# A change to a kernel

A Trainium2 kernel in raw Bass. Each change is traced through the code before it is run; then its result is given, and at the end why.

## The inputs

From the reference program:

~~~python
D_MODEL = 1024
BATCH = 1
SEQ = 1024
DEPTH = 2
PE_DIM = 256
HEAD_DIM = 64
ROPE_THETA = 10000.0
ATT_WIDTH = 3 * D_MODEL // 8
ATT_HEADS = ATT_WIDTH // HEAD_DIM
Q_RANK = D_MODEL // 4
IDX_HEADS = 8
IDX_DIM = 64
TOPK_MAX = 256
Q_BLOCK = 128
RWKV_WIDTH = 3 * D_MODEL // 8
RWKV_HEADS = RWKV_WIDTH // HEAD_DIM
DECAY_RANK = 64
ICLR_RANK = 64
GATE_RANK = 128
GN_EPS = 64e-5
POOL_WINDOWS = (2, 4, 8, 16)
POOL_WIDTH = D_MODEL - ATT_WIDTH - RWKV_WIDTH
POOL_GROUP = POOL_WIDTH // len(POOL_WINDOWS)
A_SIZES = (Q_RANK, HEAD_DIM, HEAD_DIM, IDX_DIM, IDX_HEADS)
B_SIZES = (RWKV_WIDTH, RWKV_WIDTH, RWKV_WIDTH, DECAY_RANK, ICLR_RANK, GATE_RANK)
A_COLS = sum(A_SIZES)
B_COLS = sum(B_SIZES)
N_IN = A_COLS + B_COLS + POOL_WIDTH
MIX_WIDTH = ATT_WIDTH + RWKV_WIDTH + POOL_WIDTH
D_FF = 4 * D_MODEL
ALPHA = (2 * DEPTH) ** 0.25
BETA = (8 * DEPTH) ** -0.25
LN_EPS = 1e-5
RMS_EPS = 1e-6
kernel_name = 'hymba_dsa_rwkv7_pool_deepnorm'
~~~

The reference program's inputs, by name, type and shape:

~~~text
x: float32 [1, 1024, 1024]
p: float32 [2, 1, 1024, 256]
positions: int32 [1, 1024]
ln_emb_g: float32 [1024]
ln_emb_b: float32 [1024]
w_in: float32 [2, 1024, 2120]
w_uq: float32 [2, 256, 384]
w_uqi: float32 [2, 256, 512]
attn_norm_g: float32 [2, 384]
rwkv_mu: float32 [2, 1408]
rwkv_w0: float32 [2, 384]
rwkv_w2: float32 [2, 64, 384]
rwkv_a0: float32 [2, 384]
rwkv_a2: float32 [2, 64, 384]
rwkv_g2: float32 [2, 128, 384]
rwkv_k_k: float32 [2, 384]
rwkv_k_a: float32 [2, 384]
rwkv_r_k: float32 [2, 6, 64]
rwkv_lnx_g: float32 [2, 384]
rwkv_lnx_b: float32 [2, 384]
pool_w: float32 [2, 4, 64, 64]
pool_scale: float32 [2, 256]
w_out: float32 [2, 1024, 1024]
ln1_g: float32 [2, 1024]
ln1_b: float32 [2, 1024]
mlp_w1: float32 [2, 1024, 4096]
mlp_w2: float32 [2, 4096, 1024]
pe_proj: float32 [2, 256, 1024]
pe_gate: float32 [2, 1024, 1024]
pe_gate_b: float32 [2, 1024]
ln2_g: float32 [2, 1024]
ln2_b: float32 [2, 1024]
~~~

## The kernel

This version passes the check below. Parts that the changes do not touch are left out, as marked.

~~~python
from contextlib import ExitStack
import numpy as np
import concourse.bass as bass
from concourse import mybir
F32 = mybir.dt.float32
F32R = mybir.dt.float32r
I32 = mybir.dt.int32
ALU = mybir.AluOpType
ACT = mybir.ActivationFunctionType
ds = bass.ds
P = 128
DM = 1024
S = 1024
DEPTH = 2
KT = DM // P
HALF = 512
# ... lines 17 to 27 left out
FB = 8
# ... lines 29 to 41 left out
ZW = 18
# ... lines 43 to 45 left out
B_OF = {WA: BW, GL: BG, **{R0 + i: BR + i for i in range(3)}, **{K0 + i: BK + i for i in range(3)},
# ... lines 47 to 49 left out
for _name, _w in (("mu", 11), ("w0", 3), ("a0", 3), ("kk", 3), ("ka", 3), ("rk", 3), ("lg", 3), ("lb", 3),
                  ("ag", 3), ("ps", 2), ("l1g", 8), ("l1b", 8), ("gb", 8), ("l2g", 8), ("l2b", 8)):
# ... lines 52 to 63 left out
GAP = 2
N_F = 2 * FT
N_WOUT, N_GATE, N_MLP = KT, KT + GAP, FB * N_F
W_LAYER = ZW + N_WOUT + N_GATE + N_MLP
MLP0 = ZW + N_WOUT + N_GATE
# ... lines 69 to 87 left out
def mix_plan():
    z = [("z", i, hf) for i in range(ZW) for hf in range(2)]
# ... lines 90 to 97 left out
    def whole_blocks():
        return [i for i in range(ZW) if ("z", i, 1) in z[:at]]
# ... lines 100 to 112 left out
    plan += z[at:] + attention_items(NB - 1) + [("shift", i, 0) for i in range(shifted, ZW)] + [("rms", 0, 0)]
# ... lines 114 to 129 left out
def trunk(nc, xT, pT, pos, w_in, w_uq, w_lr, w_pool, w_out, w_gate, w_pe, w_1, w_2, par, emb, con1, con2, out):
    cs_dram = nc.dram_tensor("cs_scratch", (2, P, S), F32, kind="Internal").ap()
    with ExitStack() as ctx:
        def sb(name, shape, scope=ctx, dt=F32):
            return scope.enter_context(nc.sbuf_tensor(name, shape, dt))
        def sem(name):
            return ctx.enter_context(nc.semaphore(name))
# ... lines 137 to 142 left out
        def par_col(name, i):
            return PAR[:, PCOL[name] + i:PCOL[name] + i + 1]
        ident, block_ones, mean_ones, causal = cc("ident"), cc("block"), cc("mean"), cc("causal")
        ff = ExitStack()
        XH = sb("XH", [P, KT, S], ff, F32R)
        XL = sb("XL", [P, KT, S], ff, F32R)
# ... lines 149 to 157 left out
        PZ = sb("PZ", [P, 2, S])
        BZ = sb("BZ", [P, 11, S])
# ... lines 160 to 171 left out
        PT = sb("PT", [P, 2, NB, P], m)
# ... lines 173 to 183 left out
        SHT = sb("SHT", [P, 2, POOL_HALO + HALF], m)
# ... lines 185 to 218 left out
        VS = BZ[:, BW, 0:3 * P].rearrange("p (a b) -> p a b", a=3)
        NS = BZ[:, BW, 3 * P:6 * P].rearrange("p (c a b) -> p c a b", c=2, a=3)
        GT = AM[:, 0:3, 2, :]
        MT = AM[:, 3:6, 2, :]
        loop.close()
        post = ExitStack()
        G1 = sb("G1", [P, 3, S], post)
        G4 = sb("G4", [P, 3, S], post)
        G2 = sb("G2", [P, 2, 3, NB // 2, 2], post)
        G3 = KK
        post.close()
        m.close()
        m = ExitStack()
# ... lines 232 to 243 stand in the diff
        m.close()
        banks = [ctx.enter_context(nc.psum_tensor(f"bank{i}", [P, HALF], F32)) for i in range(4)]
        wide1 = ctx.enter_context(nc.psum_tensor("wide1", [P, 2 * HALF], F32))
        wide2 = ctx.enter_context(nc.psum_tensor("wide2", [P, 2 * HALF], F32))
        BK_ = [banks[0][:, :], banks[1][:, :], banks[2][:, :], banks[3][:, :], wide1[:, 0:HALF], wide1[:, HALF:],
               wide2[:, 0:HALF], wide2[:, HALF:]]
        WIDE = [wide1, wide2]
        NARROW = [BK_[2], BK_[3]]
        w_landed = [sem(f"w_landed{i}") for i in range(RING)]
        w_used = sem("w_used")
        tables_landed, uqi_landed, uq_landed = sem("tables_landed"), sem("uqi_landed"), sem("uq_landed")
        par_landed, dup_landed, rwkv_landed, pe_landed = (
            sem(n) for n in ("par_landed", "dup_landed", "rwkv_landed", "pe_landed"))
        x_landed = [sem(f"x_landed{i}") for i in range(2)]
        pos_landed, con_landed, cs_stored, out_stored = (
            sem(n) for n in ("pos_landed", "con_landed", "cs_stored", "out_stored"))
        met = sem("met")
        passed = sem("passed")
        MEETS = 4
# ... lines 263 to 268 stand in the diff
        wide_uses, narrow_uses = ([], []), []
        for kind, b, h in plan:
            if kind in ("lg", "s", "pt"):
                wide_uses[h % 2].append((kind, b, h))
            elif kind == "rms":
                for c in range(3):
                    wide_uses[c % 2].append(("o", c))
            elif kind in ("vt", "iq", "q") or (kind == "pv" and h == 0):
                narrow_uses.append((kind, b))
        zbank = [Bank(sem(f"z_full{i}"), sem(f"z_free{i}"), list(range(ZW))) for i in range(2)]
        wide = [Bank(sem(f"wide_full{i}"), sem(f"wide_free{i}"), wide_uses[i]) for i in range(2)]
        narrow = Bank(sem("narrow_full"), sem("narrow_free"), narrow_uses, [("pv", b) for b in range(NB)])
        kik_done, relu_used, topk_done, bias_ready = (
            sem(n) for n in ("kik_done", "relu_used", "topk_done", "bias_ready"))
        max_ready, probs_ready, pv_done, sumsq_ready, rms_std, rms_done = (
            sem(n) for n in ("max_ready", "probs_ready", "pv_done", "sumsq_ready", "rms_std", "rms_done"))
# ... lines 285 to 291 left out
        prep = [Bank(sem(f"prep_full{i}"), sem(f"prep_free{i}"), prep_uses[i]) for i in range(4)]
        prep_no = {u: n % 2 for n, u in enumerate(prep_seq)}
        tanh_done, key_sq, key_norm = (sem(n) for n in ("tanh_done", "key_sq", "key_norm"))
# ... lines 295 to 305 left out
        rb = [Bank(sem(f"rw_full{i}"), sem(f"rw_free{i}"), loop_uses[i]) for i in range(8)]
        bank_of_head = [4, 5, 6, 7, 0, 1]
        px_ones, exps_ready, v_staged, tilde_ready, masked, decay_used, inv_ready = (
            sem(n) for n in ("px_ones", "exps_ready", "v_staged", "tilde_ready", "masked", "decay_used", "inv_ready"))
# ... lines 310 to 315 left out
        post_full, post_vector, post_scalar = (sem(n) for n in ("post_full", "post_vector", "post_scalar"))
        y_rstd = sem("y_rstd")
        y_sq, y_scaled, y_affine, bonus_in, bonus_half = (
            sem(n) for n in ("y_sq", "y_scaled", "y_affine", "bonus_in", "bonus_half"))
# ... lines 320 to 327 left out
        D_USES = (N_WOUT + KT + FB * N_DENSE) // 2
        d_full = [sem(f"d_full{i}") for i in range(4)]
        d_free = [sem(f"d_free{i}") for i in range(4)]
        pe_full = [sem(f"pe_full{i}") for i in range(4)]
        pe_free = [sem(f"pe_free{i}") for i in range(4)]
        gate_ready, relu_h, square_ready, high_ready, low_ready, w_high = (
            sem(n) for n in ("gate_ready", "relu_h", "square_ready", "high_ready", "low_ready", "w_high"))
        w_low, high_x, low_x = sem("w_low"), sem("high_x"), sem("low_x")
        m_high, m_low = sem("m_high"), sem("m_low")
        N_SPLIT = N_WOUT + KT + FB * N_F
        def split_seq(i):
            return i - ZW - (GAP if i >= MLP0 else 0)
        def last_tile(i):
            if i < MLP0:
                return i - ZW
            j = i - MLP0
            return N_WOUT + KT + (j if j < FT else FT + 2 * (j - FT) + 1)
        mixed = [A3[:, i, :] for i in range(3)] + [BZ[:, BR + i, :] for i in range(3)] + [PZ[:, i, :] for i in range(2)]
        block = ctx.enter_context(nc.Block())
        def hs(hf):
            return slice(hf * HALF, (hf + 1) * HALF)
        def meet(e, L, n):
            e.drain().then_inc(met, 1)
            e.wait_ge(met, met_value(L, n))
            settle(e)
        def settle(e):
            e.sem_inc(passed, 1)
# ... lines 355 to 361 left out
        def _(e):
# ... lines 363 to 365 left out
            for hf in range(2):
                e.dma_start(Y[:, :, hs(hf)], xT[:, :, hs(hf)]).then_inc(x_landed[hf], 16)
            def weight_block(L, i):
                e.wait_ge(w_used, L * W_LAYER + (i + 1))
                if i < ZW:
                    src = w_in[ds(L, 1), i]
                elif i < ZW + N_WOUT:
                    src = w_out[ds(L, 1), i - ZW]
                else:
                    src = w_gate[ds(L, 1), i - ZW - N_WOUT]
                e.dma_start(WR[:, i % RING, :, :], src[0]).then_inc(w_landed[i % RING], 16)
            with e.Fori(0, DEPTH) as L:
# ... lines 378 to 386 left out
                for hf in range(2):
                    e.wait_ge(kik_done, L * 2 + (hf + 1))
                    e.dma_start(A3[HD:P, 2, hs(hf)], A3[0:HD, 2, hs(hf)]).then_inc(dup_landed, 16)
                    e.dma_start(IK2[0:HD, hs(hf)], IK2[HD:P, hs(hf)]).then_inc(dup_landed, 16)
# ... lines 391 to 393 left out
                for i in range(6, ZW + RING):
# ... lines 395 to 401 left out
                settle(e)
                for i in range(ZW + RING, MLP0 - GAP):
                    weight_block(L, i)
                    if i == ZW + N_WOUT + 1:
                        e.wait_ge(d_full[3], L * D_USES + N_WOUT // 2)
                        settle(e)
                        e.dma_start(PE_IN[:, :, :], pT[ds(L, 1)][0]).then_inc(pe_landed, 16)
                        e.dma_start(PEW[:, :, :, :], w_pe[ds(L, 1)][0]).then_inc(pe_landed, 16)
# ... lines 410 to 414 left out
                         .then_inc(w_landed[i % RING], 16)
            e.wait_ge(ln_out, 16 * (1 + 2 * DEPTH))
            e.dma_start(out, X[:, :, :]).then_inc(out_stored, 16)
            e.wait_ge(out_stored, 16)
        @block.tensor
        def _(e):
            def layer_norm(u, landed=None):
                for hf in range(2):
                    if landed:
                        e.wait_ge(landed[hf], 16)
                    for kt in range(KT):
                        mm = e.matmul(BK_[4 + hf], mean_ones, Y[:, kt, hs(hf)], start=kt == 0, stop=kt == KT - 1)
# ... lines 427 to 435 stand in the diff
                e.sem_inc(b.free, 1)
            for s in d_free + pe_free:
                e.sem_inc(s, 1)
            e.sem_inc(relu_used, 2)
            e.wait_ge(con_landed, 32)
            layer_norm(0, x_landed)
            e.drain().then_inc(met, 1)
            def ring_wait(L, i):
                e.wait_ge(w_landed[i % RING], L * landed_per_layer(i % RING) + landed_before(i))
            def z_half(L, i, hf):
                if hf == 0:
                    ring_wait(L, i)
# ... lines 448 to 450 left out
                for kt in range(KT):
                    if i == 0:
                        e.wait_ge(ln_out, L * 32 + (hf * KT + kt + 1))
                    mm = e.matmul(BK_[hf], WR[:, i % RING, kt, :], X[:, kt, hs(hf)], start=kt == 0, stop=kt == KT - 1)
# ... lines 455 to 464 left out
            def logits(L, b, h):
# ... lines 466 to 469 left out
                for c in range(0, n, HALF):
                    c1 = min(n, c + HALF)
# ... lines 472 to 474 left out
            def attention(L, what, b, h):
                n, w, lo = (b + 1) * P, h % 2, HD * (h % 2)
                if what == "s":
# ... lines 478 to 480 left out
                    for c in range(0, n, HALF):
                        c1 = min(n, c + HALF)
# ... lines 483 to 499 left out
            def rwkv_tile(T):
                def free(bank, use):
                    e.wait_ge(rb[bank].free, rb[bank].before(T, use))
                for bank, use, src, ready in ((0, "tA", None, 1), (1, "tV", VS, 0), (2, "tB", BH, 4), (3, "tK", KH, 5)):
                    if ready:
                        e.wait_ge(tilde_ready, T * N_TILDE + ready)
# ... lines 506 to 508 left out
                    for p in range(NP):
                        mm = e.transpose(BK_[bank][:, p * P:(p + 1) * P], AR[:, p, 0, :] if src is None else src[:, p, :],
# ... lines 511 to 580 left out
                for c in range(2):
                    bank, use, lo = 6 + c, f"M{c}", CH * c
                    free(bank, use)
                    settle(e)
# ... lines 585 to 601 left out
                def chain(c):
# ... lines 603 to 605 left out
                    for g in range(2):
                        free(g, ("SE", "SO")[g] + str(c))
                        settle(e)
# ... lines 609 to 634 left out
            def head_sums(bank, squares, hf):
                for i in range(NP):
                    for t in range(NB // 2):
                        c, q = (i * (NB // 2) + t) * 2, hf * HALF + t * P
# ... lines 639 to 647 left out
            with e.Fori(0, DEPTH) as L:
# ... lines 649 to 683 left out
                for what, i in prep_seq:
# ... lines 685 to 688 left out
                    for hf in range(2):
                        b = prep[2 * n + hf]
                        e.wait_ge(b.free, b.before(L, (what, i)))
                        if what in "wa":
                            mm = e.matmul(BK_[2 * n + hf], LWA[:, "wa".index(what), i, :], BZ[:, BW, hs(hf)],
# ... lines 694 to 700 left out
                        else:
                            mm = e.matmul(BK_[2 * n + hf], PW[:, i, :], PZ[:, i, hs(hf)], start=True, stop=True)
# ... lines 703 to 708 left out
                for n, (what, i) in enumerate(post_seq):
                    for hf in range(2):
                        if n >= 4:
                            post_read(e, L, post_seq[n - 4], hf)
                        if what == "var":
                            e.wait_ge(y_sq, L * 6 + (2 * (NP - 1) + hf + 1))
                            mm = head_sums(post_bank((what, i), hf), G1, hf)
                        elif what == "spread":
                            e.wait_ge(y_rstd, L + 1)
                            mm = head_spread(post_bank((what, i), hf), G2, i, hf)
                        else:
                            if what == "bonus":
                                e.wait_ge(bonus_in, L * 3 + (i + 1))
                            w, x = {"mean": (block_ones, LP[:, i, hs(hf)]), "bonus": (block_ones, G3[:, i, hs(hf)]),
                                    "gate": (LG[:, i, :], BZ[:, BG, hs(hf)])}[what]
# ... lines 724 to 733 stand in the diff
                            if ready:
                                ready(kt, hf)
                            w, q = ws(kt), hs(hf)
                            e.matmul(BK_[b], WH[:, s, w, :], high[:, kt, q], start=kt == 0, stop=False)
                            e.matmul(BK_[b], WH[:, s, w, :], low[:, kt, q], start=False, stop=False)
                            mm = e.matmul(BK_[b], WL[:, s, w, :], high[:, kt, q], start=False, stop=kt == kts - 1)
                        mm.then_inc(d_full[b], 1)
                for mt in range(KT):
                    dense(mt, ZW + mt, lambda kt: kt, MH, ML,
                          ready=(lambda kt, hf: e.wait_ge(m_low, L * KT + (kt + 1)) if hf == 0 else None)
                          if mt == 0 else None)
                for b in range(4):
# ... lines 746 to 762 stand in the diff
                        dense(N_WOUT + KT + j, MLP0 + j, lambda kt: kt, XH, XL, f=f)
                    for n in range(KT):
                        dense(N_WOUT + KT + FT + n, MLP0 + FT + n // 2, lambda kt: n % 2 * FT + kt, HH, HL, FT, f,
                              (lambda kt, hf: e.wait_ge(low_ready, L * (2 * FT * FB) + f * (2 * FT) + (2 * kt + hf + 1)))
                              if n == 0 else None)
                for b in range(4):
                    e.wait_ge(d_free[b], L * D_USES + (D_USES + 1))
                layer_norm(L * 2 + 2)
# ... lines 771 to 798 stand in the diff
                    e.activation(BZ[:, 4 + j, :], BZ[:, 7 - j, :], ACT.Sin, scale=cc("sgn", 1) if j else 1.0)\
                     .then_inc(cos_ready, 1)
                for j in range(2):
                    e.wait_ge(cos_ready, j + 1)
                    e.dma_start(cs_dram[j], BZ[:, 4 + j, :]).then_inc(cs_stored, 16)
            layer_norm(0, lambda kt: EMB[:, kt:kt + 1], lambda kt: EMB[:, KT + kt:KT + kt + 1], X, between=tables)
            e.wait_ge(cs_stored, 32)
            meet(e, 0, -1)
            def attention(L, what, b, h):
                n, w, seq = (b + 1) * P, h % 2, b * NH + h
                if what == "s":
                    e.wait_ge(max_ready, L * (NB * NH) + (seq + 1))
                    e.activation(PB[:, w, 0:n], PB[:, w, 0:n], ACT.Exp, bias=NM[:, b, h:h + 1],
                                 scale=HD ** -0.5, accum_out=SM[:, b, h:h + 1]).then_inc(probs_ready, 1)
                else:
# ... lines 814 to 816 left out
                    e.activation(PT[:, w, 0:b + 1, :], WIDE[w][:, 0:n].rearrange("p (k q) -> p k q", q=P),
                                 ACT.Copy).then_inc(wide[w].free, 1)
            def exps(t):
                sl = slice(t * P, (t + 1) * P) if isinstance(t, int) else ds(t * P, P)
# ... lines 821 to 824 left out
                e.activation(VS, BZ[:, BV:BV + 3, sl], ACT.Copy).then_inc(v_staged, 1)
            def rwkv_tile(T, t, more):
                sl = slice(t * P, (t + 1) * P) if isinstance(t, int) else ds(t * P, P)
                def copy(bank, use, dst, src):
                    e.wait_ge(rb[bank].full, rb[bank].written(T, use))
                    e.activation(dst, src, ACT.Copy).then_inc(rb[bank].free, 1)
# ... lines 831 to 848 left out
                for g in range(2):
                    po = HD * g
                    e.wait_ge(rb[(3, 5)[g]].full, rb[(3, 5)[g]].written(T, ("YE", "YO")[g]))
                    e.activation(LP[po:po + HD, :, sl], BK_[(3, 5)[g]][po:po + HD, 0:3 * P]
                                 .rearrange("p (a t) -> p a t", a=3), ACT.Copy).then_inc(rb[(3, 5)[g]].free, 1)
            with e.Fori(0, DEPTH) as L:
                for kind, b, h in plan:
                    if kind == "z" and b not in (KIK, KIKSW):
                        if b in (CQ0, CQ1):
                            dst = A3[:, b - CQ0, :]
                        elif b == VAIW:
                            dst = PT[:, 0, :, :].rearrange("p k q -> p (k q)")
                        elif b in (PZ0, PZ1):
                            dst = PZ[:, b - PZ0, :]
                        else:
                            dst = BZ[:, B_OF[b], :]
# ... lines 865 to 868 left out
                        e.activation(dst[:, hs(h)], BK_[h], ACT.Copy).then_inc(zbank[h].free, 1)
# ... lines 870 to 876 left out
                    elif kind == "rms":
# ... lines 878 to 881 left out
                        for c in range(3):
                            w = c % 2
                            e.wait_ge(wide[w].full, wide[w].written(L, ("o", c)))
                            e.activation(A3[:, c, :], WIDE[w][:, :], ACT.Copy, scale=par_col("ag", c))\
                             .then_inc(wide[w].free, 1)
                meet(e, L, 0)
                for i in range(NP):
                    for hf in range(2):
                        e.activation(T1[:, i, hs(hf)], BZ[:, BK + i, hs(hf)], ACT.Square, scale=par_col("kk", i))\
                         .then_inc(key_sq, 1)
                e.activation(BZ[0:HD, BW, :], BZ[0:HD, BW, :], ACT.Tanh).then_inc(tanh_done, 1)
                for what, i in prep_seq:
# ... lines 894 to 896 left out
                    for hf in range(2):
# ... lines 898 to 900 left out
                        if what == "w":
                            ins = e.activation(LP[:, i, hs(hf)], ps, ACT.Sigmoid, bias=par_col("w0", i))
                        elif what == "a":
                            ins = e.activation(KA[:, i, hs(hf)], ps, ACT.Sigmoid, bias=par_col("a0", i))
# ... lines 905 to 907 left out
                        else:
                            ins = e.activation(PZ[:, i, hs(hf)], ps, ACT.Copy, scale=par_col("ps", i))
# ... lines 910 to 916 left out
                for i in range(NP):
                    for hf in range(2):
                        post_read(e, L, ("mean", i), hf)
                        e.activation(G1[:, i, hs(hf)], LP[:, i, hs(hf)], ACT.Square).then_inc(y_sq, 1)
                    e.activation(G3[:, i, :], BZ[:, BR + i, :], ACT.Copy, scale=par_col("rk", i))\
# ... lines 922 to 927 left out
                for i in range(NP):
                    e.wait_ge(y_scaled, L * 3 + (i + 1))
                    e.activation(LP[:, i, :], LP[:, i, :], ACT.Identity, bias=par_col("lb", i),
                                 scale=par_col("lg", i)).then_inc(y_affine, 1)
                meet(e, L, 2)
                def split_high(L, i, f=0):
                    e.wait_ge(w_landed[i % RING], L * landed_per_layer(i % RING) + f * (16 * N_F // RING)
                              + landed_before(i))
                    if i >= MLP0 + 2:
                        n = last_tile(i - 2)
                        e.wait_ge(d_full[2 * (n % 2) + 1], L * D_USES + f * (N_DENSE // 2) + (n // 2 + 1))
                    elif i >= MLP0:
                        n = N_WOUT + KT - 2 + (i - MLP0)
                        e.wait_ge(d_full[2 * (n % 2) + 1], L * D_USES + f * (N_DENSE // 2) + (n // 2 + 1))
                    elif i >= ZW + 2:
                        n = last_tile(i - 2)
                        e.wait_ge(d_full[2 * (n % 2) + 1], L * D_USES + (n // 2 + 1))
                    e.activation(WH[:, split_seq(i) % 2, :, :], WR[:, i % RING, :, :], ACT.Copy).then_inc(w_high, 1)
                split_high(L, ZW)
                for kt in range(KT):
# ... lines 948 to 957 stand in the diff
                        e.wait_ge(d_full[b], L * D_USES + ((N_WOUT + mt) // 2 + 1))
                        e.activation(RB[:, b, :], BK_[b], ACT.Sigmoid, bias=par_col("gb", mt)).then_inc(gate_ready, 1)
                with e.Fori(0, FB) as f:
                    split_high(L, MLP0, f)
                    for j in range(FT):
                        split_high(L, MLP0 + j + 1, f)
                        n = N_WOUT + KT + j
                        for hf in range(2):
                            b = 2 * (n % 2) + hf
                            e.wait_ge(d_full[b], L * D_USES + f * (N_DENSE // 2) + (n // 2 + 1))
                            e.activation(RB[:, b, :], BK_[b], ACT.Relu).then_inc(relu_h, 1)
                        for hf in range(2):
                            b = 2 * (n % 2) + hf
                            e.wait_ge(square_ready, L * (2 * FT * FB) + f * (2 * FT) + (2 * j + hf + 1))
                            e.activation(HH[:, j, hs(hf)], RB[:, b, :], ACT.Copy).then_inc(high_ready, 1)
                    for j in range(FT + 1, N_F):
                        split_high(L, MLP0 + j, f)
                layer_norm(L * 2 + 2, lambda kt: par_col("l2g", kt), lambda kt: par_col("l2b", kt), X)
# ... lines 976 to 981 stand in the diff
                e.tensor_tensor(d, tile[:, HALF - 1:S - 1], tile[:, HALF:S], ALU.subtract)
                e.drain()
                e.tensor_scalar(d, d, mu, None, ALU.mult)
                e.drain()
                e.tensor_tensor(tile[:, HALF:S], tile[:, HALF:S], d, ALU.add)
                e.drain()
                e.tensor_scalar(d[:, 0:1], tile[:, 0:1], -1.0, None, ALU.mult)
                e.tensor_tensor(d[:, 1:HALF], tile[:, 0:HALF - 1], tile[:, 1:HALF], ALU.subtract)
                e.drain()
                e.tensor_scalar(d, d, mu, None, ALU.mult)
                e.drain()
                e.tensor_tensor(tile[:, 0:HALF], tile[:, 0:HALF], d, ALU.add)
                e.drain()
            def pool(j):
                z, n = PZ[:, j, :], POOL_HALO + HALF
                for hf in (1, 0):
                    src, dst = SHT[:, 0, :], SHT[:, 1, :]
                    if hf == 1:
                        e.tensor_tensor(dst[:, 1:n], z[:, S - n + 1:S], z[:, S - n:S - 1], ALU.add)
                    else:
                        e.memset(dst[:, 0:POOL_HALO], 0.0)
                        e.tensor_copy(dst[:, POOL_HALO:POOL_HALO + 1], z[:, 0:1])
                        e.tensor_tensor(dst[:, POOL_HALO + 1:n], z[:, 1:HALF], z[:, 0:HALF - 1], ALU.add)
                    e.drain()
                    valid = 1
                    for step in (2,) if j == 0 else (2, 4, 8):
                        src, dst, valid = dst, src, valid + step
                        e.tensor_tensor(dst[:, valid:n], src[:, valid:n], src[:, valid - step:n - step], ALU.add)
                        e.drain()
                    first = 0
                    for lo, win in ((0, src), (HD, dst)):
# ... lines 1013 to 1020 left out
                        e.tensor_tensor(z[q, hs(hf)], win[q, POOL_HALO:n], z[q, hs(hf)], ALU.subtract)
                        e.drain()
            def tilde(T, t, last=None):
                sl = slice(t * P, (t + 1) * P) if isinstance(t, int) else ds(t * P, P)
# ... lines 1025 to 1027 left out
                if last is not None:
# ... lines 1029 to 1036 left out
                for dst, src in ((BH, BT), (KH, KTL)):
                    for p in range(NP):
                        ins = e.tensor_tensor(dst[:, p, :].rearrange("p (c t) -> p c t", c=2),
# ... lines 1040 to 1042 left out
                if last is not None:
# ... lines 1044 to 1056 left out
            with e.Fori(0, DEPTH) as L:
                e.wait_ge(par_landed, L * 16 + 16)
                settle(e)
                e.memset(WK[:, 1, 0:P], 0.0).then_inc(bias_ready, 1)
                e.tensor_copy(WK[:, 1, P:2 * P], causal).then_inc(bias_ready, 1)
                for kind, b, _ in plan:
                    if kind == "bias":
                        n, w = (b + 1) * P, b % 2
                        e.wait_ge(topk_done, L * NTOP + (b - FIRST_TOPK + 1))
                        e.tensor_tensor(WK[:, w, 0:n], WK[:, w, 0:n], SC[:, w, 0:n], ALU.subtract)
# ... lines 1067 to 1069 left out
                    elif kind == "shift" and b in B_OF:
                        for hf in range(2):
                            e.wait_ge(zbank[hf].free, zbank[hf].read(L, b))
                        shift(BZ[:, B_OF[b], :], par_col("mu", B_OF[b]))
# ... lines 1074 to 1082 left out
                    level_masks(L * NB + t)
                    tilde(L * NB + t + 1, t + 1, L * NB + t)
                level_masks(L * NB + (NB - 1))
                for i in range(NP):
                    e.wait_ge(bonus_half, L * 3 + (i + 1))
                    settle(e)
                    e.tensor_tensor(G3[:, i, :], G3[:, i, :], BZ[:, BK + i, :], ALU.mult).then_inc(bonus_in, 1)
                meet(e, L, 2)
                def split_low(i, f=0):
                    s = split_seq(i) % 2
                    e.wait_ge(w_high, L * N_SPLIT + f * N_F + (split_seq(i) + 1))
                    e.tensor_tensor(WL[:, s, :, :], WR[:, i % RING, :, :], WH[:, s, :, :].bitcast(F32), ALU.subtract)
                    e.drain().then_inc(w_low, 1)
# ... lines 1096 to 1108 stand in the diff
                        e.tensor_tensor(Y[:, kt, hs(hf)], Y[:, kt, hs(hf)], BK_[4 + hf], ALU.subtract)\
                         .then_inc(ln_xc, 1)
# ... lines 1111 to 1122 stand in the diff
            e.drain()
            e.tensor_scalar(BZ[:, 1, :], BZ[:, 1, :], cc("invf", 1), None, ALU.mult)
            e.drain()
            def reduced_angle(j, quarter):
                e.tensor_scalar(BZ[:, 2, :], BZ[:, 1, :], 1 / TWO_PI, quarter, ALU.mult, ALU.add)
                e.drain()
                e.tensor_scalar(BZ[:, 2, :], BZ[:, 2, :], MAGIC, None, ALU.add)
                e.drain()
                e.tensor_scalar(BZ[:, 2, :], BZ[:, 2, :], MAGIC, None, ALU.subtract)
                e.drain()
                e.scalar_tensor_tensor(BZ[:, 3, :], BZ[:, 2, :], -C1F, BZ[:, 1, :], ALU.mult, ALU.add)
                e.drain()
                e.scalar_tensor_tensor(BZ[:, 3, :], BZ[:, 2, :], -C2F, BZ[:, 3, :], ALU.mult, ALU.add)
                e.drain()
                e.scalar_tensor_tensor(BZ[:, j, :], BZ[:, 2, :], -C3F, BZ[:, 3, :], ALU.mult, ALU.add)
                e.drain()
                if quarter:
                    e.tensor_scalar(BZ[:, j, :], BZ[:, j, :], float(np.pi / 2), None, ALU.add)
# ... lines 1141 to 1149 left out
            layer_norm(0, last_angle)
            meet(e, 0, -1)
            def rotate(L, use, dst, n):
# ... lines 1153 to 1156 left out
                e.tensor_tensor(dst[:, :, :], ps[0], spread(CT[:, q], n), ALU.mult)
                e.tensor_tensor(T2[:, 0:n, :], ps[1], spread(ST[:, q], n), ALU.mult)
                e.drain()
                e.tensor_tensor(dst[:, :, :], dst[:, :, :], T2[:, 0:n, :], ALU.add).then_inc(narrow.free, 1)
            def scores(L, b, h):
# ... lines 1162 to 1168 left out
                else:
                    e.scalar_tensor_tensor(SC[:, s, 0:n], R[:, w, 0:n], IW[:, b, h:h + 1], SC[:, s, 0:n],
                                           ALU.mult, ALU.add).then_inc(relu_used, 1)
                e.drain()
                if h == IH - 1:
                    e.tensor_tensor(SC[:, s, b * P:n], SC[:, s, b * P:n], causal, ALU.add)
# ... lines 1175 to 1186 left out
            def maximum(L, b, h):
# ... lines 1188 to 1192 left out
                settle(e)
                e.tensor_tensor_reduce(out=PB[:, w, 0:n], in0=WIDE[w][:, 0:n], in1=bias, scale=1.0,
                                       scalar=-3e38, op0=ALU.add, op1=ALU.max, accum_out=MX[:, b, h:h + 1])\
# ... lines 1196 to 1199 left out
            def finish_attention(L, b):
# ... lines 1201 to 1207 left out
                e.tensor_tensor_reduce(out=T2[:, 0:3, :].rearrange("p a t -> p (a t)"), in0=o, in1=o, scale=1.0,
                                       scalar=0.0, op0=ALU.mult, op1=ALU.add, accum_out=SS[:, b:b + 1])
                e.drain()
            def rwkv_tile(T):
# ... lines 1212 to 1222 left out
                for g in range(2):
# ... lines 1224 to 1228 left out
                    e.tensor_tensor(TI[:, g::2, :], TI[:, g::2, :], spread(ident, 3), ALU.add)
                    e.tensor_tensor(TT[:, g::2, :], TT[:, g::2, :], spread(ident, 3), ALU.add)\
# ... lines 1231 to 1236 left out
                for i in range(1, LEVELS + 1):
                    for g in range(2):
                        full(g, ("XE", "XO")[g] + str(i))
                        e.tensor_tensor(XS[:, g::2, :], BK_[g][:, 0:3 * P].rearrange("p (h c) -> p h c", h=3),
                                        spread(ident, 3), ALU.add).then_inc(rb[g].free, 1)
                for c in range(2):
                    full(6 + c, f"M{c}")
                    m = MT[:, :, CH * c:CH * (c + 1)]
                    e.tensor_tensor(m, BK_[6 + c][:, 0:3 * HD].rearrange("p (a b) -> p a b", a=3), m, ALU.add)
# ... lines 1246 to 1248 left out
                e.tensor_tensor(GT, BK_[2][:, 0:3 * P].rearrange("p (a t) -> p a t", a=3), AR[:, :, 1, :], ALU.add)\
                 .then_inc(rb[2].free, 1)
                for c in range(2):
                    for g in range(2):
                        q = slice(HD * g, HD * (g + 1))
                        full(g, ("SE", "SO")[g] + str(c))
                        e.tensor_tensor(ST8[q, 1 - c, :, :], BK_[g][q, 0:3 * HD].rearrange("p (a b) -> p a b", a=3),
                                        NS[q, c, :, :], ALU.add).then_inc(rb[g].free, 1)
            with e.Fori(0, DEPTH) as L:
                e.wait_ge(tables_landed, L * 32 + 32)
                for kind, b, h in plan:
                    if kind == "z" and b in (KIK, KIKSW):
# ... lines 1261 to 1264 left out
                        e.tensor_tensor(PB[:, b - KIK, hs(h)], BK_[h], (CT, ST)[b - KIK][:, hs(h)], ALU.mult)\
                         .then_inc(zbank[h].free, 1)
                        if b == KIKSW:
                            q = hs(h)
                            e.drain()
                            e.tensor_tensor(A3[0:HD, 2, q], PB[0:HD, 0, q], PB[0:HD, 1, q], ALU.add)
                            e.tensor_tensor(IK2[HD:P, q], PB[HD:P, 0, q], PB[HD:P, 1, q], ALU.add)
# ... lines 1272 to 1313 left out
                for i in range(NP):
                    n = prep_no[("e", i)]
                    for hf in range(2):
                        e.wait_ge(prep[2 * n + hf].full, prep[2 * n + hf].written(L, ("e", i)))
                        e.scalar_tensor_tensor(KK[:, i, hs(hf)], BZ[:, BK + i, hs(hf)], par_col("kk", i),
# ... lines 1319 to 1322 left out
                    e.tensor_scalar(T4[:, :], KA[:, i, :], 1.0, par_col("ka", i), ALU.subtract, ALU.mult)
                    e.drain()
                    e.scalar_tensor_tensor(KA[:, i, :], KK[:, i, :], -1.0, KA[:, i, :], ALU.mult, ALU.mult)
                    e.scalar_tensor_tensor(BZ[:, BK + i, :], T4[:, :], 1.0, BZ[:, BK + i, :], ALU.add, ALU.mult)
                    e.drain()
                for i in range(NP):
# ... lines 1329 to 1331 left out
                    e.tensor_tensor_scan(LP[:, i, :], RSM[:, :], LP[:, i, :], 0.0, ALU.mult, ALU.add)
# ... lines 1333 to 1336 left out
                def centre(i):
                    for hf in range(2):
                        post_written(e, L, ("mean", i), hf)
                        e.scalar_tensor_tensor(LP[:, i, hs(hf)], post_bank(("mean", i), hf), -1.0 / HD,
                                               LP[:, i, hs(hf)], ALU.mult, ALU.add).then_inc(post_vector, 1)
                def bonus(i):
                    for hf in range(2):
                        post_written(e, L, ("bonus", i), hf)
                        e.tensor_tensor(G4[:, i, hs(hf)], post_bank(("bonus", i), hf), BZ[:, BV + i, hs(hf)],
                                        ALU.mult).then_inc(post_vector, 1)
                def normalise(i):
                    for hf in range(2):
                        post_written(e, L, ("spread", i), hf)
                        e.tensor_tensor(LP[:, i, hs(hf)], LP[:, i, hs(hf)], post_bank(("spread", i), hf), ALU.mult)\
                         .then_inc(post_vector, 1)
                    e.drain().then_inc(y_scaled, 1)
                def gated(i):
                    e.wait_ge(y_affine, L * 3 + (i + 1))
                    e.tensor_tensor(LP[:, i, :], LP[:, i, :], G4[:, i, :], ALU.add)
                    e.drain()
                    for hf in range(2):
                        post_written(e, L, ("gate", i), hf)
                        e.tensor_tensor(BZ[:, BR + i, hs(hf)], post_bank(("gate", i), hf), LP[:, i, hs(hf)], ALU.mult)\
# ... lines 1360 to 1370 left out
                gated(0)
                normalise(2)
                gated(1)
                gated(2)
                meet(e, L, 2)
                for kt in range(KT):
                    e.wait_ge(m_high, L * KT + (kt + 1))
                    e.tensor_tensor(ML[:, kt, :], mixed[kt], MH[:, kt, :].bitcast(F32), ALU.subtract)\
                     .then_inc(m_low, 1)
                for mt in range(KT):
                    for hf in range(2):
                        b = 2 * (mt % 2) + hf
# ... lines 1383 to 1394 stand in the diff
                        e.wait_ge(pe_full[b], L * 4 + (mt // 2 + 1))
                        e.wait_ge(gate_ready, L * 16 + (2 * mt + hf + 1))
                        e.tensor_tensor(RST[:, hf, :], RB[:, b, :], BK_[4 + b], ALU.mult).then_inc(pe_free[b], 1)
                        e.drain()
                        e.scalar_tensor_tensor(Y[:, mt, hs(hf)], Y[:, mt, hs(hf)], ALPHA, RST[:, hf, :],
                                               ALU.mult, ALU.add).then_inc(d_free[b], 1)
                with e.Fori(0, FB) as f:
                    for j in range(FT):
                        n = N_WOUT + KT + j
                        for hf in range(2):
                            b = 2 * (n % 2) + hf
                            e.wait_ge(relu_h, L * (2 * FT * FB) + f * (2 * FT) + (2 * j + hf + 1))
                            e.tensor_tensor(RB[:, b, :], RB[:, b, :], RB[:, b, :], ALU.mult).then_inc(square_ready, 1)
                        for hf in range(2):
                            b = 2 * (n % 2) + hf
                            e.wait_ge(high_ready, L * (2 * FT * FB) + f * (2 * FT) + (2 * j + hf + 1))
                            e.tensor_tensor(HL[:, j, hs(hf)], RB[:, b, :], HH[:, j, hs(hf)].bitcast(F32),
                                            ALU.subtract).then_inc(low_ready, 1)
                            e.drain().then_inc(d_free[b], 1)
                    for i in range(KT):
                        n = N_WOUT + KT + FT + i
                        for hf in range(2):
                            b = 2 * (n % 2) + hf
                            e.wait_ge(d_full[b], L * D_USES + f * (N_DENSE // 2) + (n // 2 + 1))
                            e.tensor_tensor(Y[:, i, hs(hf)], Y[:, i, hs(hf)], BK_[b], ALU.add).then_inc(d_free[b], 1)
                layer_norm(L * 2 + 2)
# ... lines 1421 to 1436 left out
    before, upto = same & (i[:, None] < i[None]), same & (i[:, None] <= i[None])
# ... lines 1438 to 1453 left out
        L, _, M = w.shape
# ... lines 1455 to 1508 left out
~~~

## The check

Each version is built for the chip and then run in the instruction-level simulator with its race detector on. The run must end, and the outputs must be finite and agree with the reference within bounds. A version can fail by a data race, a semaphore race, a deadlock, NaN or inf, wrong values, a read of memory that it has not written, or a refusal by the build. The simulator fills memory that was never written with NaN and refuses most reads of bytes that still belong to an earlier tile.

## Change 1, to the kernel above

~~~diff
--- before.py
+++ after.py
@@ -232,12 +232,12 @@
         Y = sb("Y", [P, KT, S], m)
         WH = sb("WH", [P, 2, KT, P], m, F32R)
         WL = sb("WL", [P, 2, KT, P], m, F32R)
-        SQ = sb("SQ", [P, 2, HALF], m)
-        STD = sb("STD", [P, 2, HALF], m)
-        RST = sb("RST", [P, 2, HALF], m)
         out_only = ExitStack()
         ML = sb("ML", [P, KT, S], out_only, F32R)
         out_only.close()
+        SQ = sb("SQ", [P, 4, HALF], m)
+        STD = sb("STD", [P, 2, HALF], m)
+        RST = sb("RST", [P, 2, HALF], m)
         PE_IN = sb("PE_IN", [P, 2, S], m)
         PEW = sb("PEW", [P, KT, 2, P], m)
         RB = sb("RB", [P, 4, HALF], m)
@@ -263,6 +263,7 @@
         def met_value(L, n):
             return L * (4 * MEETS) + 4 * (n + 2)
         cos_ready, cs_ready = sem("cos_ready"), sem("cs_ready")
+        ln_sq_later = sem("ln_sq_later")
         ln_mu, ln_xc, ln_sq, ln_sqf, ln_var, ln_std, ln_xn, ln_out = (
             sem(n) for n in ("ln_mu", "ln_xc", "ln_sq", "ln_sqf", "ln_var", "ln_std", "ln_xn", "ln_out"))
         plan = mix_plan()
@@ -427,9 +428,8 @@
                     mm.then_inc(ln_mu, 1)
                 for hf in range(2):
                     for kt in range(KT):
-                        n = hf * KT + kt
-                        e.wait_ge(ln_sq, u * 16 + (n + 1))
-                        e.matmul(BK_[6 + hf], mean_ones, SQ[:, n % 2, :], start=kt == 0, stop=kt == KT - 1)\
+                        e.wait_ge((ln_sq, ln_sq_later)[hf], u * KT + (kt + 1))
+                        e.matmul(BK_[6 + hf], mean_ones, SQ[:, 2 * hf + kt % 2, :], start=kt == 0, stop=kt == KT - 1)\
                          .then_inc(ln_sqf, 1)
             e.sem_inc(w_used, RING)
             for b in zbank + wide + [narrow] + prep + rb:
@@ -724,10 +724,10 @@
                             mm = e.matmul(post_bank((what, i), hf), w, x, start=True, stop=True)
                         mm.then_inc(post_full, 1)
                 meet(e, L, 2)
-                def dense(n, i, ws, high, low, kts=KT, f=0, ready=None):
+                def dense(n, i, ws, high, low, kts=KT, f=0, ready=None, halves=(0, 1)):
                     e.wait_ge(w_low, L * N_SPLIT + f * N_F + (split_seq(i) + 1))
                     s = split_seq(i) % 2
-                    for hf in range(2):
+                    for hf in halves:
                         b = 2 * (n % 2) + hf
                         e.wait_ge(d_free[b], L * D_USES + f * (N_DENSE // 2) + (n // 2 + 1))
                         for kt in range(kts):
@@ -746,17 +746,15 @@
                     e.wait_ge(d_free[b], L * D_USES + (N_WOUT // 2 + 1))
                 layer_norm(L * 2 + 1)
                 e.wait_ge(pe_landed, L * 32 + 32)
-                for mt in range(KT):
-                    for hf in range(2):
-                        b = 2 * (mt % 2) + hf
-                        if mt < 2:
-                            e.wait_ge(ln_std, (L * 2 + 2) * 2)
-                        e.wait_ge(pe_free[b], L * 4 + (mt // 2 + 1))
-                        for kt in range(2):
-                            mm = e.matmul(BK_[4 + b], PEW[:, mt, kt, :], PE_IN[:, kt, hs(hf)],
-                                          start=kt == 0, stop=kt == 1)
-                        mm.then_inc(pe_full[b], 1)
-                    dense(N_WOUT + mt, ZW + N_WOUT + mt, lambda kt: kt, XH, XL,
+                for mt, hf in [(0, 0), (1, 0), (0, 1), (1, 1)] + [(mt, hf) for mt in range(2, KT) for hf in range(2)]:
+                    b = 2 * (mt % 2) + hf
+                    if mt < 2:
+                        e.wait_ge(ln_std, (L * 2 + 2) * 2)
+                    e.wait_ge(pe_free[b], L * 4 + (mt // 2 + 1))
+                    for kt in range(2):
+                        mm = e.matmul(BK_[4 + b], PEW[:, mt, kt, :], PE_IN[:, kt, hs(hf)], start=kt == 0, stop=kt == 1)
+                    mm.then_inc(pe_full[b], 1)
+                    dense(N_WOUT + mt, ZW + N_WOUT + mt, lambda kt: kt, XH, XL, halves=(hf,),
                           ready=(lambda kt, hf: e.wait_ge(low_x, L * 16 + (hf * KT + kt + 1))) if mt == 0 else None)
                 with e.Fori(0, FB) as f:
                     for j in range(FT):
@@ -771,28 +769,26 @@
                 e.drain().then_inc(met, 1)
         @block.scalar
         def _(e):
-            def layer_norm(u, gain, offset, dst, high=None, between=None):
-                for n in range(2 * KT):
-                    hf, kt = n // KT, n % KT
-                    e.wait_ge(ln_xc, u * 16 + (n + 1))
-                    if n >= 2:
-                        e.wait_ge(ln_sqf, u * 16 + (n - 1))
-                    e.activation(SQ[:, n % 2, :], Y[:, kt, hs(hf)], ACT.Square).then_inc(ln_sq, 1)
+            def layer_norm(u, gain=None, offset=None, dst=None, high=None, between=None):
+                for kt in range(KT):
+                    e.wait_ge(ln_xc, u * 16 + (kt + 1))
+                    if kt >= 2:
+                        e.wait_ge(ln_sqf, u * 16 + (kt - 1))
+                    e.activation(SQ[:, kt % 2, :], Y[:, kt, hs(0)], ACT.Square).then_inc(ln_sq, 1)
                 for hf in range(2):
                     e.wait_ge(ln_sqf, u * 16 + KT * (hf + 1))
                     e.activation(STD[:, hf, :], BK_[6 + hf], ACT.Sqrt, bias=LN_EPS).then_inc(ln_std, 1)
                 if between:
                     between()
-                for n in range(2 * KT + (high is not None)):
-                    if n < 2 * KT:
-                        hf, kt = n // KT, n % KT
+                for n in range(2 * KT):
+                    hf, kt = n // KT, n % KT
+                    if high is not None:
+                        e.wait_ge(ln_out, u * 16 + (n + 1))
+                        e.activation(high[:, kt, hs(hf)], Y[:, kt, hs(hf)], ACT.Copy).then_inc(high_x, 1)
+                    else:
                         e.wait_ge(ln_xn, u * 16 + (n + 1))
                         e.activation(dst[:, kt, hs(hf)], Y[:, kt, hs(hf)], ACT.Identity, bias=offset(kt),
                                      scale=gain(kt)).then_inc(ln_out, 1)
-                    if high is not None and n > 0:
-                        hf, kt = (n - 1) // KT, (n - 1) % KT
-                        e.wait_ge(ln_out, u * 16 + n)
-                        e.activation(high[:, kt, hs(hf)], dst[:, kt, hs(hf)], ACT.Copy).then_inc(high_x, 1)
             def tables():
                 e.wait_ge(cs_ready, 1)
                 for j in range(2):
@@ -948,10 +944,11 @@
                     e.activation(MH[:, kt, :], mixed[kt], ACT.Copy).then_inc(m_high, 1)
                 for i in range(ZW + 1, ZW + N_WOUT):
                     split_high(L, i)
-                split_high(L, ZW + N_WOUT)
-                layer_norm(L * 2 + 1, lambda kt: par_col("l1g", kt), lambda kt: par_col("l1b", kt), Y, XH)
+                for i in range(2):
+                    split_high(L, ZW + N_WOUT + i)
+                layer_norm(L * 2 + 1, high=XH)
                 for mt in range(KT):
-                    if mt + 1 < KT:
+                    if 0 < mt < KT - 1:
                         split_high(L, ZW + N_WOUT + mt + 1)
                     for hf in range(2):
                         b = 2 * (mt % 2) + hf
@@ -976,6 +973,16 @@
                 meet(e, L, 3)
         @block.gpsimd
         def _(e):
+            def layer_norm(u):
+                for kt in range(KT):
+                    e.wait_ge(ln_xc, u * 16 + (KT + kt + 1))
+                    if kt >= 2:
+                        e.wait_ge(ln_sqf, u * 16 + (KT + kt - 1))
+                    if not isinstance(u, int):
+                        settle(e)
+                    y = Y[:, kt, hs(1)]
+                    e.tensor_tensor(SQ[:, 2 + kt % 2, :], y, y, ALU.mult).then_inc(ln_sq_later, 1)
+            layer_norm(0)
             meet(e, 0, -1)
             def shift(tile, mu):
                 d = SHT[:, 0, 0:HALF]
@@ -1096,13 +1103,16 @@
                     e.drain().then_inc(w_used, 1 + GAP * (i == MLP0 - GAP - 1))
                 for i in range(ZW, MLP0 - GAP):
                     split_low(i)
+                    if i == ZW + N_WOUT + 1:
+                        layer_norm(L * 2 + 1)
                 with e.Fori(0, FB) as f:
                     for i in range(N_F):
                         split_low(MLP0 + i, f)
+                layer_norm(L * 2 + 2)
                 meet(e, L, 3)
         @block.vector
         def _(e):
-            def layer_norm(u, between=None):
+            def layer_norm(u, between=None, affine=None, high_before=0):
                 for hf in range(2):
                     e.wait_ge(ln_mu, u * 2 + (hf + 1))
                     for kt in range(KT):
@@ -1111,12 +1121,27 @@
                 if between:
                     between()
                 for hf in range(2):
+                    q = hs(hf)
                     e.wait_ge(ln_std, u * 2 + (hf + 1))
                     e.reciprocal(RST[:, hf, :], STD[:, hf, :])
                     e.drain()
-                    for kt in range(KT):
-                        e.tensor_tensor(Y[:, kt, hs(hf)], Y[:, kt, hs(hf)], RST[:, hf, :], ALU.mult)\
-                         .then_inc(ln_xn, 1)
+                    if not affine:
+                        for kt in range(KT):
+                            e.tensor_tensor(Y[:, kt, q], Y[:, kt, q], RST[:, hf, :], ALU.mult).then_inc(ln_xn, 1)
+                    else:
+                        for n in range(KT + 3):
+                            if n < KT:
+                                e.tensor_tensor(Y[:, n, q], Y[:, n, q], RST[:, hf, :], ALU.mult)
+                            if 1 <= n <= KT:
+                                gain, offset = affine(n - 1)
+                                e.tensor_scalar(Y[:, n - 1, q], Y[:, n - 1, q], gain, offset, ALU.mult, ALU.add)\
+                                 .then_inc(ln_out, 1)
+                            if n >= 3:
+                                kt = n - 3
+                                e.wait_ge(high_x, high_before + (hf * KT + kt + 1))
+                                e.tensor_tensor(XL[:, kt, q], Y[:, kt, q], XH[:, kt, q].bitcast(F32), ALU.subtract)\
+                                 .then_inc(low_x, 1)
+                            e.drain()
             e.wait_ge(con_landed, 32)
             e.wait_ge(pos_landed, 16)
             e.tensor_copy(BZ[:, 1, :], BZ[:, 0, :].bitcast(I32))
@@ -1383,12 +1408,7 @@
                         e.wait_ge(d_full[b], L * D_USES + (mt // 2 + 1))
                         e.scalar_tensor_tensor(Y[:, mt, hs(hf)], X[:, mt, hs(hf)], ALPHA, BK_[b], ALU.mult, ALU.add)\
                          .then_inc(d_free[b], 1)
-                layer_norm(L * 2 + 1)
-                for n in range(2 * KT):
-                    hf, kt = n // KT, n % KT
-                    e.wait_ge(high_x, L * 16 + (n + 1))
-                    e.tensor_tensor(XL[:, kt, hs(hf)], Y[:, kt, hs(hf)], XH[:, kt, hs(hf)].bitcast(F32),
-                                    ALU.subtract).then_inc(low_x, 1)
+                layer_norm(L * 2 + 1, affine=lambda kt: (par_col("l1g", kt), par_col("l1b", kt)), high_before=L * 16)
                 for mt in range(KT):
                     for hf in range(2):
                         b = 2 * (mt % 2) + hf
~~~

### Trace

1. The hunks in order.
 - Memory: SQ grows to 4 slots; SQ, STD, RST move behind `out_only.close()`, onto ML's bytes.
 - `ln_sq_later` is added.
 - Tensor LN: half 1 waits on `ln_sq_later` and reads SQ slots 2 and 3.
 - `dense` takes `halves`; the gate loop runs (0,0), (1,0), (0,1), (1,1), then the rest.
 - Scalar LN: squares half 0 only. With `high` it does only the XH copy, waiting on `ln_out`; without it, the affine, waiting on `ln_xn`.
 - Scalar splits two gate blocks before the LN.
 - GpSimd gets `layer_norm`, at three places.
 - Vector LN: an `affine` branch does multiply, affine and XL; the old XL loop goes.

2. Space. Past WL, the old layout needed 4+4+4 KiB for SQ, STD, RST, then ML at 32 KiB: 44 KiB. The new one needs the larger of 32 and 8+4+4+8+8+8 = 40 KiB. The peak past WL falls by 4 KiB.

3. Does a write to SQ hit ML while tensor reads it? ML is read by the N_WOUT dense calls. SQ's first write in LN u=1 waits on `ln_xc`, whose subtract waits on `ln_mu`, which comes from a matmul after every ML read. The Trainium skill's TensorE page says matmuls complete in program order. STD and RST come later still through `ln_sqf` and `ln_std`. PE_IN and PEW are loaded behind `d_full[3]` reaching its N_WOUT count. RB, now at 32 to 40 KiB, no longer overlaps ML. This closes.

4. SQ slot reuse. Half 0: at kt=2 scalar waits `ln_sqf >= u*16+1`, the matmul that read slot 0; at kt=7, +6, the read of kt=5. Half 1: GpSimd at kt=2 waits u*16+9, the first half-1 matmul, which read slot 2; at kt=7, u*16+14, kt=5's read. For kt 0 and 1, `ln_xc` of the new LN follows all earlier matmuls. Tensor waits `u*KT+kt+1` on each square semaphore, and each gets 8 per LN: at u=1, 9 to 16. These counts agree. The GpSimd operands are fp32 SBUF, which it may access.

5. Does normalisation overwrite Y half 1 under GpSimd's square? Vector's half-1 multiply waits `ln_std >= u*2+2`; scalar reaches that after `ln_sqf >= u*16+16`, which needs all eight GpSimd squares. Half 0 needs u*16+8. Both are ordered.

6. Can GpSimd's position before LN u=1 deadlock? Before it, it runs `split_low` up to `ZW+N_WOUT+1`, needing `w_high` up to 10 in this layer. Scalar now issues ten `split_high` calls (8 plus 2) before its LN. The tenth waits `last_tile` = 7, so `d_full[3] >= L*D_USES+4`, given by the last output dense, before tensor's LN. No cycle is there.

7. Gate loop. Tile (1,0) runs before (0,1) and needs the ninth and tenth splits, both ready. Scalar's `if 0 < mt < KT - 1` gives blocks +2 at mt=1 through +7 at mt=6: eight in total with the first two. Block +2 overwrites WH slot 0 after `d_full[1] >= L*D_USES+5`, which is tile 8's second half, its last read. Block +3 waits for `d_full[3]` of tile 9. Banks 4 to 7 are rewritten after `ln_std >= (L*2+2)*2`, past both square roots. XL half 0 is waited for in (0,0), so (1,0) finds it ready; (0,1) waits low_x 9 to 16. This closes.

8. The vector affine branch. At n=0 it multiplies Y[0] and drains; at n=1 it multiplies Y[1], applies the affine to Y[0], and increments `ln_out`. At n=3 it waits `high_x >= high_before+1`, given by scalar after `ln_out >= u*16+1`. At n=10 it handles kt=7. Each Y tile has a drain between its multiply, affine and XL read. `ln_out` gets 16 in the LN and `low_x` 16. The wait pairs have no cycle.

9. The removed increments need a count. What still feeds `ln_xn`? The plain branch has:
 `e.tensor_tensor(Y[:, kt, q], Y[:, kt, q], RST[:, hf, :], ALU.mult).then_inc(ln_xn, 1)`
 The affine branch's multiply is `e.tensor_tensor(Y[:, n, q], Y[:, n, q], RST[:, hf, :], ALU.mult)`, with no increment. Only `ln_out` and `low_x` rise there.

10. The waiter: scalar, when `high` is None, runs `e.wait_ge(ln_xn, u * 16 + (n + 1))`. Values:
 - u=0: waits 1 to 16; vector gives 16. Passes.
 - u=1: `high=XH`, so scalar does not wait on `ln_xn`; vector's affine branch leaves it at 16.
 - u=2 (`layer_norm(L * 2 + 2, ...)`, L=0): waits 33 at n=0. Vector's plain branch raises `ln_xn` from 16 to 32 and no further.

11. Can another increment arrive? The next plain LN on vector is u=4, in layer 1. Before it, vector must pass `meet(e, L, 3)` or the waits of layer 1 that depend on scalar, and scalar stands in u=2 without having written any X tile or raised `ln_out` past 32. Tensor's first layer-1 projection waits `ln_out >= L*32+1` = 33, which only scalar's u=2 affine gives. So the missing count never comes. The old code gave 16 per LN in all three, matching `u * 16`; the offset still assumes that. The other three semaphores with an unchanged factor 16 (`ln_xc`, `ln_sqf`, `ln_out`) still get 16 per LN. A compensating `sem_inc(ln_xn, 16)` does not appear in any printed vector or scalar hunk, and the previous balance leaves no room for a hidden one.

12. Weighing. Memory aliasing, slot reuse, weight splits and half order all hold. One fault stands: after LN u=1 `ln_xn` is 16 short, so scalar in LN u=2 of the first layer would wait for 33 with 32 as the ceiling, on every schedule. No earlier race was found, so the forecast is a hang at the end of the first layer.

Verdict before the run: it deadlocks (chance of passing: 3 in 100).

### Result

The version deadlocked.

~~~text
DeadlockException: Deadlock detected!
simulate(): machine quiescent with 17 timeline(s) still parked — deadlock:
  The program has branches, so an instruction said to be still to come may never run.
  Core 0: ACT is stuck at I-6618 (Activation, kernel.py:790): ln_xn (Sem129) is 32 and must be >= 33. DVE I-9850 (TensorTensor, ker
~~~

## Trying a fix

Step 10 found this fault: ACT's `ln_xn` at 32, needing 33, is scalar's first affine wait at u=2. Only even LNs now feed `ln_xn`, so its base is `u * KT`. The DVE part is cut; no other printed wait uses `ln_xn`.

~~~diff
--- before.py
+++ after.py
@@ -787,5 +787,5 @@
                         e.activation(high[:, kt, hs(hf)], Y[:, kt, hs(hf)], ACT.Copy).then_inc(high_x, 1)
                     else:
-                        e.wait_ge(ln_xn, u * 16 + (n + 1))
+                        e.wait_ge(ln_xn, u * KT + (n + 1))
                         e.activation(dst[:, kt, hs(hf)], Y[:, kt, hs(hf)], ACT.Identity, bias=offset(kt),
                                      scale=gain(kt)).then_inc(ln_out, 1)
~~~

At u=0, 2 and 4 the base becomes 0, 16 and 32, exactly the 16 increments of each earlier plain LN. The first wait of u=2 asks for 17, which its own first multiply supplies, so it cannot pass early. Later increments come from vector in order after the counted ones. No space or instruction is added. The remaining risk is a fault in the reordered gate loop or GpSimd squares that the hang concealed, though the printed counts there agree. Chance of passing: 88 in 100.

The patched version passed the check.

The run confirms the recounted base: the check ends with right values, and the hang is gone; the patched version was not run on a chip. The patch cures the fault and gives up no overlap or part of the change. Its base `u * KT` holds only while plain layer norms alternate with affine ones. An increment on the affine multiply, with `u * 16` kept, is another place to mend.

## Why change 1 failed

The rule that decides is the code's own arithmetic: the base of a wait must equal the increments that all earlier layer norms made, those with no waiter included. Before the change each layer norm raised `ln_xn` 16 times on vector, whichever branch scalar took, and that kept `u * 16` true. A chip would hang too: the Trainium skill's page on debugging hangs lists unsatisfiable semaphore waits as a cause. That was not run.

The trace in hindsight. The forecast was right, and by the true cause. Steps 9 and 10 decided it. Step 11 showed that no later increment can arrive; the waits before layer norm 4 that it mentions lie partly in lines left out, but its other ground, the projection wait on `ln_out` at 33, follows from printed lines.

The patched version differs from the failing one only in the base of one wait, so its pass settles, under this checker, the doubts closed in steps 2 to 8: the new place of `SQ`, `STD` and `RST` over `ML`, the slot reuse between scalar and GpSimd, the reordered gate halves, and the drains in the affine pipeline. The trace named no second fault.

To carry over. When a semaphore's waits use a per-call multiple such as `u * 16` and a change gives some calls a new branch, count the increments in every branch, including calls where nobody waits on it. The shortfall appears only in the next call that does.
